# A change to a kernel

A Trainium2 kernel in raw Bass. Each change is traced through the code before it is run; then its result is given, and at the end why.

## The inputs

From the reference program:

~~~python
D_MODEL = 1024
BATCH = 1
SEQ = 1024
DEPTH = 1
DEC_BATCH = 1
DEC_SEQ = 1024
PAST_LEN = 128
GRID_W = 64
D_ATTN = D_MODEL // 2
HEAD_DIM = 64
N_Q_HEADS = D_ATTN // HEAD_DIM
N_KV_HEADS = 2
Q_PER_KV = N_Q_HEADS // N_KV_HEADS
KV_WIDTH = N_KV_HEADS * HEAD_DIM
Q_BLOCK = 128
ROPE_THETA = 10000.0
ROPE_SECTION = HEAD_DIM // 2
QK_EPS = 1e-6
D_LRU = D_MODEL - D_ATTN
N_LRU_HEADS = 8
LRU_HEAD_DIM = D_LRU // N_LRU_HEADS
CONV_WIDTH = 4
CONV_LEFT = CONV_WIDTH // 2
LRU_C = 8.0
D_MIX = D_ATTN + D_LRU
D_IN_PROJ = D_ATTN + 2 * KV_WIDTH + 2 * D_LRU
N_GROUPS = 4
EXPERTS_PER_GROUP = 4
N_EXPERTS = N_GROUPS * EXPERTS_PER_GROUP
TOP_K = 2
D_EXPERT = 256
LN_EPS = 1e-5
DEEPNORM_ALPHA = (2.0 * DEPTH) ** 0.25
DEEPNORM_BETA = (8.0 * DEPTH) ** -0.25
kernel_name = 'hymba_rglru_axial_gqa_hmoe_encoder'
~~~

The reference program's inputs, by name, type and shape:

~~~text
x_prompt: float32 [1, 1024, 1024]
x_sample: float32 [1, 1024, 1024]
ln_in_g: float32 [1024]
ln_in_b: float32 [1024]
w_in: float32 [1, 1024, 1792]
conv_w: float32 [1, 4, 512]
conv_b: float32 [1, 512]
lru_wa: float32 [1, 2, 8, 64, 64]
lru_ba: float32 [1, 2, 8, 64]
lru_wx: float32 [1, 2, 8, 64, 64]
lru_bx: float32 [1, 2, 8, 64]
lru_lambda: float32 [1, 2, 512]
q_norm_g: float32 [1, 64]
k_norm_g: float32 [1, 64]
attn_out_g: float32 [1, 512]
lru_out_g: float32 [1, 512]
w_out: float32 [1, 1024, 1024]
ln1_g: float32 [1, 1024]
ln1_b: float32 [1, 1024]
router_wg: float32 [1, 1024, 4]
router_bg: float32 [1, 4]
router_we: float32 [1, 1024, 4, 4]
router_be: float32 [1, 4, 4]
exp_w1: float32 [1, 16, 1024, 256]
exp_w3: float32 [1, 16, 1024, 256]
exp_w2: float32 [1, 16, 256, 1024]
ln2_g: float32 [1, 1024]
ln2_b: float32 [1, 1024]
~~~

## The kernel

This version passes the check below. Parts that the changes do not touch are left out, as marked.

~~~python
from contextlib import ExitStack, contextmanager
import concourse.bass as bass
from concourse import mybir
F32 = mybir.dt.float32
BF16 = mybir.dt.bfloat16
F32R = mybir.dt.float32r
I32 = mybir.dt.int32
U32 = mybir.dt.uint32
ALU = mybir.AluOpType
ACT = mybir.ActivationFunctionType
AX = mybir.AxisListType.X
P = 128
D = 1024
KD = D // P
SEQS = 2
SEQ = 1024
T = SEQS * SEQ
# ... lines 18 to 22 left out
HD = 64
NQ = 8
NKV = 2
# ... lines 26 to 37 left out
DE = 256
KE = DE // P
RW = G + NE
MT = 2 * NT + NE
# ... lines 42 to 50 left out
    def __init__(self, eng, sem, done=0):
        self.eng, self.sem, self.done, self.n = eng, sem, done, 0
# ... lines 53 to 56 left out
def rsqrt(dve, link, x, y, t, wide=False):
# ... lines 58 to 73 left out
def build(nc, x, ln_in_g, ln_in_b, w_in, conv_w, conv_b, lru_wa, lru_ba, lru_wx, lru_bx, lru_lambda,
# ... lines 75 to 80 left out
    h1_dram = nc.dram_tensor("h1_dram", (T + P, D), F32, kind="Internal").ap()
    sum_dram = nc.dram_tensor("sum_dram", (T + P, D), F32, kind="Internal").ap()
# ... lines 83 to 85 left out
    with ExitStack() as whole:
        sb = lambda n, s, d=F32: whole.enter_context(nc.sbuf_tensor(n, s, d))
        ident = sb("ident", [P, P])
        identr = sb("identr", [P, P], F32R)
        logits = sb("logits", [P, NT, RW])
        with ExitStack() as kept:
# ... lines 92 to 96 left out
            sem = kept.enter_context(semaphores(nc, "k_"))
# ... lines 98 to 115 left out
            attend(nc, w_out, attn_out_g, lru_out_g, ln1_g, ln1_b, router_wg, router_bg, router_we,
                   router_be, ident, k_hi, k_lo, v_all, lru_dram, lru_sums, h_dram, q_dram, h1_dram, sum_dram,
                   logits, wq_hi[:].rearrange("p k n -> p (k n)")[:, 0:NQ * P].rearrange("p (h t) -> p h t", h=NQ), q_in)
        sb = lambda n, s, d=F32: whole.enter_context(nc.sbuf_tensor(n, s, d))
        lists = sb("lists", [P, MT + 3], U32)
        gates = sb("gates", [P, MT])
        tile_expert = sb("tile_expert", [P, MT], I32)
        split_at = sb("split_at", [P, MT], I32)
        pair_live = sb("pair_live", [P, MT // 2], I32)
        last_tile = sb("last_tile", [P, 1], I32)
        tables = (lists, tile_expert, split_at, pair_live, last_tile)
        with ExitStack() as kept:
            sb = lambda n, s, d=F32: kept.enter_context(nc.sbuf_tensor(n, s, d))
            up_w = [sb(n, [P, 2, KD, 2 * DE], d) for n, d in (("up_raw", F32), ("up_hi", F32R), ("up_lo", F32R))]
            down_w = [sb(n, [P, 2, KE, D], d) for n, d in (("down_raw", F32), ("down_hi", F32R), ("down_lo", F32R))]
            route(nc, ident, logits, gates, *tables, exp_w1, exp_w3, exp_w2, up_w, down_w)
            with semaphores(nc, "s_") as sem:
# ... lines 133 to 141 stand in the diff
    def sem(name):
        held.append(nc.alloc_semaphore(prefix + name))
        return held[-1]
    yield sem
    nc.clear_and_free_semaphores(held)
    nc.all_engine_barrier()
def row(ap, n):
    return ap.rearrange("(o n) -> o n", o=1).broadcast_to([P, n])
def project_xy(nc, x, ln_g, ln_b, w_in, ident, identr, xc_dram, y_dram, k_hi, k_lo, v_all, wq_raw, wq_hi, raw, wq_lo,
               spare, h_dram, ht_hi_dram, ht_lo_dram, lru_vectors, lru_rows, quarter_decay, nhalf_decay):
    with ExitStack() as ctx:
        sb = lambda n, s, d=F32: ctx.enter_context(nc.sbuf_tensor(n, s, d))
        ps = lambda n, s, d=F32: ctx.enter_context(nc.psum_tensor(n, s, d))
        sem = ctx.enter_context(semaphores(nc, "a_"))
        NF = 2 * FT
        NB = 4
        BW = NF * P // NB
# ... lines 159 to 161 left out
        g_b = sb("ln_in_g_b", [P, D])
        b_b = sb("ln_in_b_b", [P, D])
# ... lines 164 to 189 left out
        x_in = [sem(f"x_tile_loaded{j}") for j in range(2)]
# ... lines 191 to 215 left out
        block = ctx.enter_context(nc.Block())
        @block.sync
        def _(sp):
            w_rows = w_in[0].rearrange("(k p) n -> p k n", p=P)[:, :, QKVW:QKVW + NF * P]
            def load_tile(t):
                sp.dma_start(xt[t % 2], x[t * P:(t + 1) * P, :]).then_inc(x_in[t % 2], 16)
            for t in range(2):
                load_tile(t)
            for b in range(NB):
                if b == 0:
                    sp.dma_start(g_b[:], row(ln_g, D)).then_inc(ln_sem, 16)
                    sp.dma_start(b_b[:], row(ln_b, D)).then_inc(ln_sem, 16)
# ... lines 228 to 243 left out
        def _(pool):
            pool.memset(ident[:], 0.0).then_inc(id_sem, 1)
# ... lines 246 to 248 left out
            for t in range(2, NT):
                pool.wait_ge(hg_done, t + 1)
                pool.tensor_tensor(ht[t % 2], ht[t % 2], b_b[:], ALU.add).then_inc(h_done, 1)
        @block.tensor
        def _(pe):
# ... lines 254 to 262 left out
            def project(c, f):
# ... lines 264 to 270 left out
                cols = slice(f * P, (f + 1) * P)
# ... lines 272 to 282 left out
        def _(act):
            def split(b):
                cols = slice(b * BW, (b + 1) * BW)
                act.wait_ge(w_in_sem[b], 16)
                act.activation(w_hi[:, :, cols], raw[:, :, cols], ACT.Copy).then_inc(hi_made, 1)
            def normalise(c):
                act.wait_ge(stats_done, c)
                for j in range(2):
                    act.activation(xt[j], xt[j], ACT.Identity, bias=shift[:, j:j + 1], scale=rstd[:, j:j + 1])\
                       .then_inc(xn_done, 1)
            def turn(c):
                u = c % 2
                for j in range(2):
# ... lines 296 to 300 left out
                    act.activation(t_hi[u][:, j], tps[j][:], ACT.Copy).then_inc(hi_done, 1)
# ... lines 302 to 311 left out
            def evict(c, f):
                n = NF * c + f
                if f < FT:
# ... lines 315 to 317 left out
                    act.activation(xw[:, f, HALO:HALO + CH], acc[f % ACCS][:, 0:CH], ACT.Copy).then_inc(acc_free, 1)
# ... lines 319 to 354 left out
            for c in range(NC):
                for f in range(NF):
# ... lines 357 to 371 left out
                    if c == NC - 1 and f < FT:
                        for k in (2 * f, 2 * f + 1):
# ... lines 374 to 377 left out
                            act.activation(wq_hi[:, k, :], wq_raw[:, k, :], ACT.Copy).then_inc(wq_made, 1)
# ... lines 379 to 388 left out
        def _(dve):
            link = Chain(dve, dve_link)
            dve.wait_ge(id_sem, 2)
            dve.tensor_copy(identr[:], ident[:]).then_inc(id_sem, 1)
            def split(f):
                cols = slice(f * P, (f + 1) * P)
# ... lines 395 to 397 left out
            def norms(c):
                for j in range(2):
                    dve.wait_ge(x_in[j], 16 * c + 16)
# ... lines 401 to 413 left out
            def whole_norm():
                dve.wait_ge(ln_sem, 32)
                for t in range(2):
                    dve.scalar_tensor_tensor(ht[t], xt[t], mv[:, t, 0:1], g_b[:], ALU.subtract, ALU.mult).then_inc(hg_done, 1)
                    dve.wait_ge(hg_done, t + 1)
                    dve.scalar_tensor_tensor(ht[t], ht[t], rstd[:, t:t + 1], b_b[:], ALU.mult, ALU.add).then_inc(h_done, 1)
            def gain(c):
                for j in range(2):
# ... lines 422 to 425 left out
                    dve.tensor_tensor(ht[j], xt[j], g_b[:], ALU.mult).then_inc(hg_done, 1)
            def turn(c, j):
# ... lines 428 to 511 left out
        for n, src in enumerate((lru_ba, lru_bx)):
# ... lines 513 to 515 left out
def qkv_lru(nc, raw, w_hi, w_lo, spare, q_g, k_g, rope, identr, ht_hi_dram, ht_lo_dram, k_hi, k_lo, v_all, q_dram,
            lru_wa, lru_wx, xc_dram, y_dram, lru_dram, gb, quarter_decay, nhalf_decay, lru_sums, q_in):
    with ExitStack() as ctx:
        sb = lambda n, s, d=F32: ctx.enter_context(nc.sbuf_tensor(n, s, d))
        ps = lambda n, s, d=F32: ctx.enter_context(nc.psum_tensor(n, s, d))
        sem = ctx.enter_context(semaphores(nc, "b_"))
# ... lines 522 to 524 left out
        TILES = [NT - 1, NT - 2] + list(range(NT - 2))
# ... lines 526 to 529 left out
        g_b = sb("qk_g_b", [P, 2, HD])
# ... lines 531 to 553 left out
        ones = sb("ones_b", [P, 2])
# ... lines 555 to 564 left out
        rows_in = sem("qk_rows_loaded")
        tab_in = sem("rope_loaded")
        c_in = [sem(f"tile_loaded{u}") for u in range(2)]
        tables = sem("rope_tables_made")
# ... lines 569 to 585 left out
        x_in = [sem(f"lru_x_loaded{j}") for j in range(2)]
# ... lines 587 to 598 left out
        ones_made = sem("ones_made_b")
        squared = sem("lru_squared")
        last_sums = sem("last_sums_done")
        block = ctx.enter_context(nc.Block())
# ... lines 603 to 605 left out
        def _(sp):
            def load_c(t):
# ... lines 608 to 610 left out
                for dst, src in ((c_hi, ht_hi_dram), (c_lo, ht_lo_dram)):
                    sp.dma_start(dst[u][:].rearrange("p k t -> p (k t)").bitcast(F32), src[TILES[t]]).then_inc(c_in[u], 16)
# ... lines 613 to 615 left out
            def load_x(n):
# ... lines 617 to 619 left out
                sp.dma_start(xc[n % 2][:], unit(xc_dram, n)).then_inc(x_in[n % 2], 16)
# ... lines 621 to 629 left out
            sp.dma_start(g_b[:, 0, :], row(q_g[0], HD)).then_inc(rows_in, 16)
            sp.dma_start(g_b[:, 1, :], row(k_g[0], HD)).then_inc(rows_in, 16)
# ... lines 632 to 658 left out
        def _(pe):
            def sums(n, out):
                pe.wait_ge(ones_made, 1)
# ... lines 662 to 679 left out
            def back(t, uses):
                u = t % 2
                pe.wait_ge(lo_done, t + 1)
                for use in (3 * t + part for part in uses):
                    if use >= 2:
                        pe.wait_ge(tr_free, use - 1)
                    for j in range(4):
                        if use < 3 * t + 2:
                            src = q_st[u][:, 4 * (use - 3 * t) + j]
                        else:
                            src = k_st[u][:, j // NKV, j % NKV]
                        last = pe.transpose(tr[use % 2][:, j, :], src.rearrange("p c d -> p (c d)"), identr[:])
                    last.then_inc(tr_done, 1)
            def gates(n, pair):
                s, f = UNITS[n]
                pe.wait_ge(x_in[n % 2], 16 * (n // 2) + 16)
# ... lines 696 to 718 left out
        def _(act):
# ... lines 720 to 724 left out
            def square(t, unit=None):
# ... lines 726 to 733 left out
                act.activation(xr[u], pj[u][:, 0:QKW], ACT.Copy).then_inc(copied, 1)
# ... lines 735 to 737 left out
            def split(t):
# ... lines 739 to 742 left out
                rows = by_head(rt[u])
# ... lines 744 to 753 left out
            def evict_k(t):
# ... lines 755 to 758 left out
                cols = slice(TILES[t] * P, (TILES[t] + 1) * P)
# ... lines 760 to 905 left out
        def _(pool):
# ... lines 907 to 935 left out
            def split(t):
                u = t % 2
                rows = by_head(rt[u])
# ... lines 939 to 951 left out
def attend(nc, w_out, attn_g, lru_g, ln_g, ln_b, router_wg, router_bg, router_we, router_be, ident,
           k_hi, k_lo, v_all, lru_dram, lru_sums, h_dram, q_dram, h1_dram, sum_dram, logits, first_q, q_in):
    with ExitStack() as ctx:
        sb = lambda n, s, d=F32: ctx.enter_context(nc.sbuf_tensor("d_" + n, s, d))
        ps = lambda n, s, d=F32: ctx.enter_context(nc.psum_tensor("d_" + n, s, d))
        sem = ctx.enter_context(semaphores(nc, "d_"))
# ... lines 958 to 962 left out
        g_b = sb("ln1_g_b", [P, D])
        b_b = sb("ln1_b_b", [P, D])
# ... lines 965 to 971 left out
        ones = sb("ones", [P, 2])
# ... lines 973 to 1004 left out
        rows_in = sem("rows_loaded_d")
        out_g_in = sem("out_g_loaded")
        raw_in = [sem(f"wo_raw_loaded{j}") for j in range(2)]
        ones_made = sem("ones_made")
# ... lines 1009 to 1047 left out
        block = ctx.enter_context(nc.Block())
# ... lines 1049 to 1120 left out
        def _(pe):
# ... lines 1122 to 1165 left out
            def project_to(out, first_k, half):
                for k in range(FT):
                    kk = first_k + k
                    cols = slice(half * 512, (half + 1) * 512)
# ... lines 1170 to 1178 left out
            def turn(src, first_k):
                turn_to(m_ps, src, first_k).then_inc(m_done, 1)
# ... lines 1181 to 1184 left out
            def aux(t, u, h, post, late):
# ... lines 1186 to 1191 left out
                if not has:
                    pe.sem_inc(m_done, 1)
                    pe.sem_inc(m_free, 1)
# ... lines 1195 to 1214 left out
                if h == 7:
                    pe.wait_ge(rows_in, 96)
# ... lines 1217 to 1226 left out
            project_to(s_ps[0][:, 512:D], FT, 1).then_inc(lru_proj, 1)
# ... lines 1228 to 1232 left out
            for n, src in enumerate((h1, s_t[1])):
                for half in range(2):
# ... lines 1235 to 1239 left out
                    turn_to(flat[half], src, half * FT).then_inc(turned, 1)
# ... lines 1241 to 1245 left out
        def _(act):
            act.sem_inc(xn_done, 1)
            act.activation(vs[:, :, :, 0], v_all[:].rearrange("p t (g d) -> p t g d", g=NKV), ACT.Copy).then_inc(vh_made, 1)
# ... lines 1249 to 1254 left out
            def read_o(t, i):
                act.wait_ge(ot_done, PAIRS * t + i + 1)
                need(act, back_done, PAIRS * t + i)
                act.activation(ot[:], ot_ps[:, 0:2 * P], ACT.Copy).then_inc(ots_done, 1)
            def head(t, u, s, h, nxt, post, beside):
# ... lines 1260 to 1265 left out
                for c in range(2):
                    act.wait_ge(tr_done[c], n + 1)
                    act.activation(pt_hi[:, c * HALF:(c + 1) * HALF, h % 2], pt_ps[c][:], ACT.Copy).then_inc(pth_done[c], 1)
                if nxt[0]:
                    exp(*nxt[0])
                if not post:
                    act.wait_ge(raw_in[h % 2], 16 * (h // 2 + 1))
                    act.wait_ge(out_g_in, 32)
                    act.activation(w_hi[:, h, :], raw[h % 2][:], ACT.Copy, scale=out_g[:, h:h + 1]).then_inc(hi_made, 1)
                beside()
            def aux(t, u, h, post, late):
# ... lines 1277 to 1284 left out
                if h in (3, 5) and late:
                    part = slice(0, FT) if h == 3 else slice(FT, KD)
                    act.wait_ge(m_done, NQ * t + h + 1)
                    act.activation(h1t[:, part], m_ps[:].rearrange("p (k t) -> p k t", k=FT), ACT.Copy).then_inc(m_free, 1)
                if h == 7:
                    act.wait_ge(y_in, 16 * t + 16)
                    act.wait_ge(m_done, NQ * t + 7)
                    act.activation(m_hi[:, FT:KD], yt[:], ACT.Copy).then_inc(yh_done, 1)
# ... lines 1293 to 1295 left out
            act.activation(m_hi[:, 0:FT], m_ps[:].rearrange("p (k t) -> p k t", k=FT), ACT.Copy).then_inc(mh_done, 1)
# ... lines 1297 to 1299 left out
            for n in range(2):
                if n:
                    act.wait_ge(routed, 1)
                for half in range(2):
                    act.wait_ge(turned, 2 * n + half + 1)
                    out = m_ps[:].rearrange("p (k t) -> p k t", k=FT) if half == 0 else pt_ps[0][:]
                    act.activation(h1t[:, half * FT:(half + 1) * FT], out, ACT.Copy).then_inc(h1t_read, 1)
        @block.vector
        def _(dve):
            dve.memset(ones[:], 1.0).then_inc(ones_made, 1)
            dve.memset(var[:], 1.0).then_inc(ones_made, 1)
            dve.tensor_tensor(fold[:], ident[:, 0:HD], ident[:, HD:2 * HD], ALU.add).then_inc(ones_made, 1)
            dve.wait_ge(ones_made, 3)
# ... lines 1313 to 1463 left out
        def _(pool):
            def affine(t, u):
# ... lines 1466 to 1468 left out
                for half in range(2):
                    part = slice(half * 512, (half + 1) * 512)
                    pool.tensor_tensor(h1[:, part], s_t[u][:, part], g_b[:, part], ALU.mult).then_inc(hg_done, 1)
                    pool.wait_ge(hg_done, 2 * t + half + 3)
                    pool.tensor_tensor(h1[:, part], h1[:, part], b_b[:, part], ALU.add).then_inc(h1_done, 1)
            pool.sem_inc(hg_done, 2)
            pool.wait_ge(rows_in, 96)
# ... lines 1476 to 1479 left out
def load_expert(sp, exp_w1, exp_w3, exp_w2, up_raw, down_raw, e, b, loaded):
    part = lambda w: w[0][bass.ds(e, 1)].rearrange("o (k p) n -> p (o k) n", p=P)
    sp.dma_start(up_raw[:, b, :, 0:DE], part(exp_w1)).then_inc(loaded, 16)
    sp.dma_start(up_raw[:, b, :, DE:2 * DE], part(exp_w3)).then_inc(loaded, 16)
    sp.dma_start(down_raw[:, b], part(exp_w2)).then_inc(loaded, 16)
def route(nc, ident, logits, gates, lists, tile_expert, split_at, pair_live, last_tile,
          exp_w1, exp_w3, exp_w2, up_w, down_w):
    with ExitStack() as ctx:
        sb = lambda n, s, d=F32: ctx.enter_context(nc.sbuf_tensor("r_" + n, s, d))
        sem = ctx.enter_context(semaphores(nc, "r_"))
# ... lines 1490 to 1512 left out
        ones = sb("ones", [P, P], BF16)
# ... lines 1514 to 1568 left out
        counted = sem("counted")
        vals_done = sem("token_values_done")
        pairs_hot = sem("pairs_hot")
        spread = sem("numbers_spread")
# ... lines 1573 to 1576 left out
        block = ctx.enter_context(nc.Block())
        @block.gpsimd
        def _(pool):
# ... lines 1580 to 1582 left out
            pool.memset(ones[:], 1.0).then_inc(made, 1)
# ... lines 1584 to 1610 left out
        def _(act):
# ... lines 1612 to 1614 left out
            act.activation(lanes[:], lane_f[:].unsqueeze(2).broadcast_to([P, P, PAIRS]), ACT.Copy).then_inc(spread, 1)
            act.wait_ge(gap_done, 1)
            act.activation(x2[:], gap[:], ACT.Exp).then_inc(x2_done, 1)
            act.activation(tiles[:], tile_f[:].unsqueeze(2).broadcast_to([P, MT, PAIRS]), ACT.Copy).then_inc(spread, 1)
            act.wait_ge(w_in[0], 48)
            for w in (up_w, down_w):
                act.activation(w[1][:, 0], w[0][:, 0], ACT.Copy).then_inc(hi_made, 1)
            act.wait_ge(hi_made, 2)
        @block.vector
        def _(dve):
# ... lines 1625 to 1686 left out
            dve.wait_ge(spread, 2)
# ... lines 1688 to 1717 left out
            link(dve.tensor_copy(lists[:, 0:MT], found[:]))
            link(dve.tensor_copy(gates[:], list_ps[:, 4]))
            link(dve.tensor_tensor(gates[:], gates[:], list_ps[:, 3], ALU.add))
            link(dve.tensor_tensor(gates[:], gates[:], list_ps[:, 2], ALU.add))
        @block.tensor
        def _(pe):
# ... lines 1724 to 1727 left out
            pe.matmul(tot_ps[:].rearrange("p (e t) -> p e t", e=NE), ones[:], m, start=True, stop=True).then_inc(counted, 1)
            pe.wait_ge(zeroed, 1)
            for n in range(KEPT_BUSY):
                pe.matmul(busy_ps[:], ones[:], busy[:], start=True, stop=True)
            for n in range(PAIRS):
# ... lines 1733 to 1744 stand in the diff
        UP_POOL = 3
        DOWN_POOL = 1
        up_raw, up_hi, up_lo = up_w
        down_raw, down_hi, down_lo = down_w
        ix = [sb(f"ix{u}", [P, 1], U32) for u in range(2)]
        xg = [sb(f"xg{u}", [P, D]) for u in range(2)]
# ... lines 1751 to 1758 left out
        yt = [sb(f"yt{u}", [P, D]) for u in range(2)]
# ... lines 1760 to 1765 left out
        x_in = [sem(f"rows_gathered{u}") for u in range(2)]
# ... lines 1767 to 1776 left out
        xl_done = [sem(f"xt_lo_done{c}") for c in range(2)]
# ... lines 1778 to 1780 left out
        h_done = sem("hid_transposed")
        hh_done = sem("ht_hi_done")
        hl_done = sem("ht_lo_done")
        y_done = [sem(f"y_done{c}") for c in range(2)]
# ... lines 1785 to 1791 stand in the diff
            return eng.value_load(tile_expert[0:1, bass.ds(j, 1)], min_val=0, max_val=NE - 1)
        def beside_first_tile(eng, j, split):
            flag = eng.value_load(split_at[0:1, bass.ds(j, 1)], min_val=0, max_val=1)
            with eng.If(flag > 0):
                split(eng.value_load(tile_expert[0:1, bass.ds(j, 1)], min_val=0, max_val=NE - 2) + 1)
# ... lines 1797 to 1799 left out
        def make_up_lo(eng, e, i, made):
            rows = slice(i * (KD // UP_PARTS), (i + 1) * (KD // UP_PARTS))
            eng.wait_ge(up_hi_made, UP_PARTS * e + i + 1)
            eng.nop(nofuse=True)
            eng.tensor_tensor(buffer(up_lo, e, rows), buffer(up_raw, e, rows), buffer(up_hi, e, rows).bitcast(F32),
                              ALU.subtract).then_inc(made, 1)
        def make_down_lo(eng, e, k, made):
            row_k = slice(k, k + 1)
# ... lines 1808 to 1811 left out
        def run_tiles(eng, begin, ahead, split_first, up, turn, down, turn_hid, split_rest, last_down=None):
            def tile(j, u, is_first=False):
                begin(j, u)
                if split_first:
                    beside_first_tile(eng, j, split_first)
                up(j, u)
                turn(j + 1, 1 - u)
                ahead(j + 3, 1 - u)
                if not is_first:
                    down(j - 1, 1 - u)
                turn_hid(j, u)
                if split_rest:
                    beside_first_tile(eng, j, split_rest)
            last = eng.value_load(last_tile[0:1, 0:1], min_val=1, max_val=MT - 1)
            last_expert = expert_of(eng, last) if last_down else None
            turn(0, 0)
            ahead(2, 0)
            tile(0, 0, is_first=True)
            tile(1, 1)
            def pair(n, then=None):
                flag = eng.value_load(pair_live[0:1, bass.ds(n, 1)], min_val=0, max_val=1)
                with eng.If(flag > 0):
                    for u in range(2):
                        tile(2 * n + u, u)
                    if then:
                        then()
            pair(1)
            with eng.Fori(1, MT // 4) as n:
                pair(2 * n, lambda: pair(2 * n + 1))
            if last_down:
                last_down(last, 1, last_expert)
            else:
                down(last, 1)
            return last
        def skip(j, u):
# ... lines 1847 to 1852 stand in the diff
                for b in range(2):
                    sp.wait_ge(w_in[b], 48 * n + 48)
                    sp.sem_inc(w_ready, 1)
                    for made, parts in lo_parts:
                        sp.wait_ge(made, parts * (2 * n + b + 1))
                        sp.nop(nofuse=True)
                    load_expert(sp, exp_w1, exp_w3, exp_w2, up_raw, down_raw, 2 * n + 2 + b, b, w_in[b])
            for b in range(2):
                sp.wait_ge(w_in[b], 48 * (NE // 2))
                sp.sem_inc(w_ready, 1)
            last = sp.value_load(last_tile[0:1, 0:1], min_val=1, max_val=MT - 1)
            sp.wait_ge(y_added, 16 * last + 16)
            sp.nop(nofuse=True)
            for t in range(EARLY):
                sp.dma_start(first_rows[t], sum_dram[t * P:(t + 1) * P, :]).then_inc(rows_in[t], 16)
        @block.gpsimd
        def _(pool):
            def ahead(j, u):
                pool.wait_ge(ix_done, j + 1)
                pool.nop(nofuse=True)
                pool.indirect_dma_start(xg[u][:], None, h1_dram, bass.IndirectOffsetOnAxis(ix[u][:, 0:1], 0))\
                    .then_inc(x_in[u], 16)
# ... lines 1875 to 1877 left out
            def down(j, u):
                pool.wait_ge(gate_done, j + 1)
                pool.nop(nofuse=True)
                pool.wait_ge(yt_done[0], j + 2)
                pool.nop(nofuse=True)
                pool.wait_ge(yt_done[1], j + 2)
                pool.nop(nofuse=True)
                need(pool, y_added, 16 * j)
                pool.nop(nofuse=True)
                pool.indirect_dma_start(sum_dram, bass.IndirectOffsetOnAxis(sx[u][:, 0:1], 0), yt[u][:], None,
# ... lines 1888 to 1891 left out
            last = run_tiles(pool, skip, ahead, None, skip, skip, down, skip, split_rest)
            pool.wait_ge(y_added, 16 * last + 16)
            pool.nop(nofuse=True)
            pool.wait_ge(x_in[1], 8 * last + 24)
# ... lines 1896 to 1901 stand in the diff
                pe.wait_ge(x_in[u], 8 * (j - u) + 16)
                for c in range(2):
                    pe.wait_ge(xl_done[c], j + 1)
                    for i in range(HALF):
                        k = c * HALF + i
                        last = pe.transpose(t_ps[c][:, i, :], xg[u][:, k * P:(k + 1) * P], ident[:])
                    last.then_inc(t_done[c], 1)
            def up(j, u):
# ... lines 1910 to 1912 left out
                for k in range(KD):
                    if k % HALF == 0:
                        pe.wait_ge(xl_done[k // HALF], j + 2)
                    w = [buffer(part, e, slice(k, k + 1)).rearrange("p o n -> p (o n)") for part in (up_hi, up_lo)]
                    last = three_pass(pe, a_ps[:], (xt_hi[u][:, k, :], xt_lo[u][:, k, :]), w, k == 0, k == KD - 1)
                last.then_inc(a_done, 1)
            def turn_hid(j, u):
                pe.wait_ge(hid_done, j + 2)
                pe.wait_ge(hl_done, j + 1)
                for k in range(KE):
                    last = pe.transpose(h_ps[:, k, :], hid[:, k * P:(k + 1) * P], ident[:])
                last.then_inc(h_done, 1)
            def down(j, u):
                down_with(j, u, expert_of(pe, j))
            def down_with(j, u, e):
# ... lines 1928 to 1930 left out
                for c in range(2):
                    pe.wait_ge(yt_done[c], j + 1)
                    for k in range(KE):
                        w = [buffer(part, e, slice(k, k + 1)).rearrange("p o n -> p (o n)")[:, c * 512:(c + 1) * 512]
# ... lines 1935 to 1941 stand in the diff
            act.sem_inc(up_hi_made, UP_PARTS)
            act.sem_inc(down_hi_made, DOWN_PARTS)
            for c in range(2):
                act.sem_inc(yt_done[c], 1)
            def split_up(e, parts):
                for i in parts:
                    rows = slice(i * (KD // UP_PARTS), (i + 1) * (KD // UP_PARTS))
                    act.wait_ge(go, 1)
                    act.activation(buffer(up_hi, e, rows), buffer(up_raw, e, rows), ACT.Copy).then_inc(up_hi_made, 1)
# ... lines 1951 to 1953 left out
            def split_rest(e):
                for k in range(DOWN_PARTS):
                    act.wait_ge(go, 1)
                    act.activation(buffer(down_hi, e, slice(k, k + 1)), buffer(down_raw, e, slice(k, k + 1)), ACT.Copy)\
# ... lines 1958 to 1961 left out
            def up(j, u):
# ... lines 1963 to 1965 left out
            def turn(j, u):
                for c in range(2):
                    act.wait_ge(t_done[c], j + 1)
                    act.activation(xt_hi[u][:, c * HALF:(c + 1) * HALF], t_ps[c][:], ACT.Copy).then_inc(xh_done[c], 1)
            def down(j, u):
                act.wait_ge(gate_done, j + 1)
                for c in range(2):
                    act.wait_ge(y_done[c], j + 1)
                    act.activation(yt[u][:, c * 512:(c + 1) * 512], y_ps[c][:], ACT.Copy, scale=gate[u][:, 0:1])\
                       .then_inc(yt_done[c], 1)
            def turn_hid(j, u):
                act.wait_ge(h_done, j + 1)
                act.activation(ht_hi[:], h_ps[:], ACT.Copy).then_inc(hh_done, 1)
            run_tiles(act, begin, skip, split_first, up, turn, down, turn_hid, split_rest)
        @block.vector
        def _(dve):
            dve.sem_inc(a_done, 1)
            dve.sem_inc(hid_done, 1)
            dve.sem_inc(hl_done, 1)
            for c in range(2):
                dve.sem_inc(xl_done[c], 1)
            def index(j, u):
                dve.nop(nofuse=True)
                dve.tensor_copy(ix[u][:], lists[:, bass.ds(j, 1)]).then_inc(ix_done, 1)
# ... lines 1990 to 2000 left out
            def up(j, u):
                dve.wait_ge(sg_done, j + 1)
                dve.tensor_tensor(hid[:], sg[:], a_ps[:, DE:2 * DE], ALU.mult).then_inc(hid_done, 1)
            def turn(j, u):
                for c in range(2):
                    part = slice(c * HALF, (c + 1) * HALF)
                    dve.wait_ge(xh_done[c], j + 1)
                    dve.tensor_tensor(xt_lo[u][:, part], t_ps[c][:], xt_hi[u][:, part].bitcast(F32), ALU.subtract)\
                       .then_inc(xl_done[c], 1)
            def turn_hid(j, u):
                dve.wait_ge(hh_done, j + 1)
                dve.tensor_tensor(ht_lo[:], h_ps[:], ht_hi[:].bitcast(F32), ALU.subtract).then_inc(hl_done, 1)
                need(dve, y_added, 16 * (j - 1))
                dve.nop(nofuse=True)
# ... lines 2015 to 2029 stand in the diff
        NG = len(SIZES)
        POOL_GAIN = (0, 1, 2)
        DVE_ALL = (7, 11, 14, 15)
        ACT_SUMS = (4, 5)
# ... lines 2034 to 2045 stand in the diff
        small = [ctx.enter_context(nc.psum_tensor(f"c_small{j}", [P, 8, GT], F32)) for j in range(2)]
        mv = [s[:, 0:2, :].rearrange("p m n -> p (m n)").rearrange("p (n m) -> p n m", m=2) for s in small]
        nhalf, tmp = [[s[:, m, :] for s in small] for m in (2, 3)]
        guess = sb("guess", [P, GT])
        rstd = [sb(f"rstd{g}", [P, GT]) for g in range(NG)]
        shift = [sb(f"shift{g}", [P, GT]) for g in range(NG)]
        less_mean = [sb(f"less_mean{g}", [P, GT]) for g in range(NG)]
        total = [sb(f"total{g}", [P, GT]) for g in range(NG)]
# ... lines 2054 to 2060 stand in the diff
        pool_gain = sem("pool_gain_done")
        dve_link = sem("dve_link")
        mv_done = sem("mean_var_done")
        root_done = sem("root_done")
        ln_done = sem("stats_done")
        xn_done = sem("normalised")
        xg_done = sem("gain_done")
        o_done = sem("out_done")
        own_gain = sem("dve_gain_done")
        total_done = sem("total_done")
        mean_done = sem("less_mean_done")
# ... lines 2072 to 2080 stand in the diff
                if t in DVE_ALL:
                    sp.wait_ge(own_done, DVE_ALL.index(t) + 1)
                else:
                    sp.wait_ge(o_done, ON_ACT.index(t) + 1)
                sp.dma_start(out[t * P:(t + 1) * P, :], x[t]).then_inc(stored, 16)
# ... lines 2086 to 2092 stand in the diff
                    cols = slice(512 * half, 512 * half + 512)
                    pe.matmul(wide[n][:, cols], ones[:], rows[n][:, cols], start=True, stop=True).then_inc(spread, 1)
        @block.vector
        def _(dve):
            link = Chain(dve, dve_link)
            def moments(g):
                j = g % 2
                for i in range(SIZES[g]):
                    t = FIRSTS[g] + i
                    dve.wait_ge(x_in[t], 16)
# ... lines 2103 to 2108 left out
            def norm(g):
# ... lines 2110 to 2130 left out
            def gain(g):
                for t in range(FIRSTS[g], FIRSTS[g] + SIZES[g]):
                    if t in SHARED:
                        dve.wait_ge(spread, 2)
                        dve.wait_ge(xn_done, ON_ACT.index(t) + 1)
                        dve.tensor_tensor(x[t], x[t], wide[0][:], ALU.mult).then_inc(xg_done, 1)
            def whole(g):
                for t in range(FIRSTS[g], FIRSTS[g] + SIZES[g]):
                    if t in DVE_ALL:
                        n, i = DVE_ALL.index(t), t - FIRSTS[g]
                        dve.wait_ge(spread, 4)
                        dve.wait_ge(ln_done, g + 1)
                        dve.scalar_tensor_tensor(x[t], x[t], less_mean[g][:, i:i + 1], wide[0][:], ALU.add, ALU.mult)\
                           .then_inc(own_gain, 1)
# ... lines 2145 to 2151 stand in the diff
            norm(0)
            norm(1)
            for g in range(NG):
                gain(g)
                if g + 2 < NG and g + 2 not in ACT_SUMS:
                    moments(g + 2)
                whole(g)
                if g + 2 < NG:
# ... lines 2160 to 2167 stand in the diff
                    act.wait_ge(ln_done, g - 1)
                if g in ACT_SUMS:
                    act.wait_ge(sums_done, FIRSTS[g] - FIRSTS[ACT_SUMS[0]] + n)
                    act.activation(root[j][:, 0:n], spread_sum[g][:, 0:n], ACT.Sqrt, bias=eps[:], scale=1.0 / D)\
# ... lines 2172 to 2175 left out
            def sums(t):
                g = ACT_SUMS[0] if t < FIRSTS[ACT_SUMS[1]] else ACT_SUMS[1]
                n, i = t - FIRSTS[ACT_SUMS[0]], t - FIRSTS[g]
                act.wait_ge(x_in[t], 16)
                if n:
                    act.wait_ge(sums_done, n)
                act.activation(junk[:], x[t], ACT.Copy, accum_out=total[g][:, i:i + 1]).then_inc(total_done, 1)
                act.wait_ge(total_done, n + 1)
                act.activation(less_mean[g][:, i:i + 1], total[g][:, i:i + 1], ACT.Copy, scale=-1.0 / D).then_inc(mean_done, 1)
# ... lines 2185 to 2187 left out
            def normalise(g):
                act.wait_ge(ln_done, g + 1)
                for i in range(SIZES[g]):
                    t = FIRSTS[g] + i
                    if t in DVE_ALL:
# ... lines 2193 to 2209 stand in the diff
            normalise(2)
            take_root(3)
            sums(13)
            sums(14)
            normalise(3)
            take_root(4)
            sums(15)
            normalise(4)
            take_root(5)
            normalise(5)
        @block.gpsimd
        def _(pool):
            for t in ON_ACT:
                if t in POOL_GAIN:
                    pool.wait_ge(kept_done, 2)
                    pool.wait_ge(xn_done, ON_ACT.index(t) + 1)
                    pool.tensor_tensor(x[t], x[t], g_b[:], ALU.mult).then_inc(pool_gain, 1)
                    pool.wait_ge(pool_gain, POOL_GAIN.index(t) + 1)
                    pool.wait_ge(kept_done, 4)
                else:
                    pool.wait_ge(xg_done, SHARED.index(t) + 1)
                pool.tensor_tensor(x[t], x[t], b_b[:], ALU.add).then_inc(o_done, 1)
# ... lines 2232 to 2236 left out
    grid_w, theta, half = 64, 10000.0, HD // 4
# ... lines 2238 to 2262 left out
~~~

## The check

Each version is built for the chip and then run in the instruction-level simulator with its race detector on. The run must end, and the outputs must be finite and agree with the reference within bounds. A version can fail by a data race, a semaphore race, a deadlock, NaN or inf, wrong values, a read of memory that it has not written, or a refusal by the build. The simulator fills memory that was never written with NaN and refuses most reads of bytes that still belong to an earlier tile.

## Change 1, to the kernel above

~~~diff
--- before.py
+++ after.py
@@ -133,9 +133,15 @@
                 rows_in = [sem(f"sum_rows_loaded{t}") for t in range(NT)]
                 first_rows = [up_w[0][:, b, 2 * k:2 * k + 2, :].rearrange("p k n -> p (k n)")
                               for b in range(2) for k in range(KD // 2)]
-                experts(nc, exp_w1, exp_w3, exp_w2, up_w, down_w, ident, gates, *tables, h1_dram, sum_dram,
-                        first_rows, rows_in)
-                combine(nc, ln2_g[0], ln2_b[0], sum_dram, out, first_rows, rows_in)
+                norm_rows = [sb(n, [1, D]) for n in ("c_g_row", "c_b_row")]
+                norm_ones = sb("c_ones", [1, P])
+                norm_kept = [sb(n, [P, D]) for n in ("c_g_b", "c_b_b")]
+                all_added, norm_in, norm_made = [sem(n) for n in ("all_rows_added", "norm_rows_loaded", "norm_ones_made")]
+                norm = (norm_rows, norm_ones, norm_in, norm_made)
+                with semaphores(nc, "e_") as e_sem, semaphores(nc, "c_") as c_sem, nc.Block() as block:
+                    experts(nc, e_sem, block, exp_w1, exp_w3, exp_w2, up_w, down_w, ident, gates, *tables, h1_dram,
+                            sum_dram, first_rows, rows_in, all_added, ln2_g[0], ln2_b[0], norm)
+                    combine(nc, c_sem, block, sum_dram, out, first_rows, rows_in, all_added, norm, norm_kept)
 @contextmanager
 def semaphores(nc, prefix):
     held = []
@@ -1733,12 +1739,11 @@
                 pe.wait_ge(pairs_hot, (n * PARTS // PAIRS + 1) * (1 + VALS))
                 last = pe.matmul(list_ps[:], hot_lane[:, :, n], val_tile[:, :, :, n], start=n == 0, stop=n == PAIRS - 1)
             last.then_inc(listed, 1)
-def experts(nc, exp_w1, exp_w3, exp_w2, up_w, down_w, ident, gates, lists, tile_expert, split_at, pair_live, last_tile,
-            h1_dram, sum_dram, first_rows, rows_in):
+def experts(nc, sem, block, exp_w1, exp_w3, exp_w2, up_w, down_w, ident, gates, lists, tile_expert, split_at, pair_live, last_tile,
+            h1_dram, sum_dram, first_rows, rows_in, all_added, ln_g, ln_b, norm):
     with ExitStack() as ctx:
         sb = lambda n, s, d=F32: ctx.enter_context(nc.sbuf_tensor("e_" + n, s, d))
         ps = lambda n, s, d=F32: ctx.enter_context(nc.psum_tensor("e_" + n, s, d))
-        sem = ctx.enter_context(semaphores(nc, "e_"))
         HALF = KD // 2
         UP_PARTS = 4
         DOWN_PARTS = KE
@@ -1785,7 +1790,6 @@
         yt_done = [sem(f"yt_done{c}") for c in range(2)]
         gate_done = sem("gate_ready")
         y_added = sem("y_added")
-        block = ctx.enter_context(nc.Block())
         def buffer(w, e, rows):
             return w[:, bass.ds(e % 2, 1), rows, :].rearrange("p o k n -> p (o k) n")
         def expert_of(eng, j):
@@ -1847,6 +1851,9 @@
             pass
         @block.sync
         def _(sp):
+            rows, ones, norm_in, norm_made = norm
+            for n, src in enumerate((ln_g, ln_b)):
+                sp.dma_start(rows[n][:], src.rearrange("(o n) -> o n", o=1)).then_inc(norm_in, 16)
             for b in range(2):
                 sp.sem_inc(w_in[b], 48)
             with sp.Fori(0, NE // 2 - 1) as n:
@@ -1896,6 +1903,7 @@
             pool.nop(nofuse=True)
             pool.wait_ge(x_in[0], 8 * last + 40)
             pool.nop(nofuse=True)
+            pool.sem_inc(all_added, 1)
         @block.tensor
         def _(pe):
             def turn(j, u):
@@ -1935,7 +1943,12 @@
                              for part in (down_hi, down_lo)]
                         last = three_pass(pe, y_ps[c][:], (ht_hi[:, k, :], ht_lo[:, k, :]), w, k == 0, k == KE - 1)
                     last.then_inc(y_done[c], 1)
-            run_tiles(pe, skip, skip, None, up, turn, down, turn_hid, None, down_with)
+            last = run_tiles(pe, skip, skip, None, up, turn, down, turn_hid, None, down_with)
+            for c in range(2):
+                pe.wait_ge(yt_done[c], last + 2)
+                pe.nop(nofuse=True)
+                pe.wait_ge(xl_done[c], last + 3)
+                pe.nop(nofuse=True)
         @block.scalar
         def _(act):
             act.sem_inc(go, 1)
@@ -2015,15 +2028,15 @@
                 dve.tensor_copy(gate[u][:], gates[:, bass.ds(j, 1)])
                 dve.nop(nofuse=True)
                 dve.tensor_copy(sx[u][:], lists[:, bass.ds(j, 1)]).then_inc(gate_done, 1)
+            dve.memset(norm[1][:], 1.0).then_inc(norm[3], 1)
             index(0, 0)
             index(1, 1)
             split_first(0)
             split_rest(0)
             run_tiles(dve, skip, ahead, split_first, up, turn, skip, turn_hid, split_rest)
-def combine(nc, ln_g, ln_b, sum_dram, out, first_rows, x_in):
+def combine(nc, sem, block, sum_dram, out, first_rows, x_in, all_added, norm, kept):
     with ExitStack() as ctx:
         sb = lambda n, s, d=F32: ctx.enter_context(nc.sbuf_tensor("c_" + n, s, d))
-        sem = ctx.enter_context(semaphores(nc, "c_"))
         SIZES = (2, 2, 4, 4, 2, 2)
         GT = max(SIZES)
         FIRSTS = [sum(SIZES[:g]) for g in range(len(SIZES))]
@@ -2034,12 +2047,10 @@
         ON_ACT = [t for t in range(NT) if t not in DVE_ALL]
         SHARED = [t for t in ON_ACT if t not in POOL_GAIN]
         STORES = (0, 1, 2, 3, 4, 7, 5, 6, 8, 11, 9, 10, 12, 14, 13, 15)
-        rows = [sb(n, [1, D]) for n in ("g_row", "b_row")]
-        ones = sb("ones", [1, P])
         eps = sb("eps", [P, 1])
         warm = sb("warm", [P, 1])
-        g_b = sb("g_b", [P, D])
-        b_b = sb("b_b", [P, D])
+        rows, ones, rows_in, ones_made = norm
+        g_b, b_b = kept
         x = first_rows + [sb(f"x{t}", [P, D])[:] for t in range(len(first_rows), NT)]
         stats = [sb(f"stats{j}", [P, GT, 12]) for j in range(2)]
         root = [sb(f"root{j}", [P, GT]) for j in range(2)]
@@ -2054,7 +2065,6 @@
         spread_sum = [sb(f"spread_sum{g}", [P, GT]) for g in range(NG)]
         junk = sb("junk", [P, D])
         wide = [ctx.enter_context(nc.psum_tensor("c_" + n, [P, D], F32)) for n in ("g_wide", "b_wide")]
-        rows_in = sem("rows_loaded")
         consts = sem("constants_made")
         spread = sem("rows_spread")
         kept_done = sem("rows_in_sbuf")
@@ -2072,9 +2082,9 @@
         sums_done = sem("sums_done")
         own_done = sem("dve_out_done")
         stored = sem("stored")
-        block = ctx.enter_context(nc.Block())
         @block.sync
         def _(sp):
+            sp.wait_ge(all_added, 1)
             for t in range(EARLY, NT):
                 sp.dma_start(x[t], sum_dram[t * P:(t + 1) * P, :]).then_inc(x_in[t], 16)
             for t in STORES:
@@ -2086,7 +2096,7 @@
             sp.wait_ge(stored, 16 * NT)
         @block.tensor
         def _(pe):
-            pe.wait_ge(consts, 2)
+            pe.wait_ge(ones_made, 1)
             pe.wait_ge(rows_in, 32)
             for n in range(2):
                 for half in range(2):
@@ -2145,7 +2155,7 @@
                         dve.wait_ge(own_gain, n + 1)
                         dve.scalar_tensor_tensor(x[t], x[t], rstd[g][:, i:i + 1], wide[1][:], ALU.mult, ALU.add)\
                            .then_inc(own_done, 1)
-            dve.memset(ones[:], 1.0).then_inc(consts, 1)
+            dve.wait_ge(all_added, 1)
             dve.memset(eps[:], LN_EPS / ALPHA ** 2).then_inc(consts, 1)
             moments(0)
             moments(1)
@@ -2160,8 +2170,6 @@
                     norm(g + 2)
         @block.scalar
         def _(act):
-            act.dma_start(rows[0][:], ln_g.rearrange("(o n) -> o n", o=1)).then_inc(rows_in, 16)
-            act.dma_start(rows[1][:], ln_b.rearrange("(o n) -> o n", o=1)).then_inc(rows_in, 16)
             def take_root(g):
                 j, n = g % 2, SIZES[g]
                 if g >= 2:
@@ -2193,17 +2201,17 @@
                         continue
                     act.activation(x[t], x[t], ACT.Identity, bias=shift[g][:, i:i + 1], scale=rstd[g][:, i:i + 1])\
                        .then_inc(xn_done, 1)
-            act.wait_ge(consts, 2)
+            for n, kept_row in enumerate((g_b, b_b)):
+                for half in range(2):
+                    cols = slice(512 * half, 512 * half + 512)
+                    act.wait_ge(spread, 2 * n + half + 1)
+                    act.activation(kept_row[:, cols], wide[n][:, cols], ACT.Copy).then_inc(kept_done, 1)
+            act.wait_ge(all_added, 1)
+            act.wait_ge(consts, 1)
             act.activation(warm[:], eps[:], ACT.Sqrt)
             take_root(0)
             take_root(1)
-            for n, kept in enumerate((g_b, b_b)):
-                for half in range(2):
-                    cols = slice(512 * half, 512 * half + 512)
-                    act.wait_ge(spread, 2 * n + half + 1)
-                    act.activation(kept[:, cols], wide[n][:, cols], ACT.Copy).then_inc(kept_done, 1)
-                if n == 0:
-                    normalise(0)
+            normalise(0)
             normalise(1)
             take_root(2)
             sums(12)
~~~

### Trace

1. The diff, hunk by hunk.
- Caller: SBUF `c_g_row`, `c_b_row`, `c_ones`, `c_g_b`, `c_b_b` move to the `kept` stack. Semaphores `all_added`, `norm_in`, `norm_made` are new. One `nc.Block()` now holds `experts` and `combine`.
- `experts` signature, its semaphores and its own Block: now passed in.
- `experts` sync: two row DMAs on `norm_in`, moved from scalar.
- `experts` gpsimd: `pool.sem_inc(all_added, 1)` at the end.
- `experts` tensor: waits on `yt_done[c]` and `xl_done[c]` after the tiles.
- `experts` vector: memset of `norm[1]`, inc `norm_made`.
- `combine`: local rows, ones, `g_b`, `b_b`, `rows_in` and Block removed. Sync, vector and scalar wait on `all_added`; tensor waits on `ones_made`. `consts` now counts 1.
- `combine` scalar: the wide-to-`kept` copies move ahead of the square roots, and `normalise(0)` comes after both roots.

2. Central question: the `ExitStack` of `experts` closes before `combine` allocates, so `c_` SBUF and PSUM can cover `e_` bytes, and no block boundary separates the users. Each engine's first access to such bytes needs an order after the last `e_` accesses to them, its own included.

3. Count of `all_added`. One increment on gpsimd, and every wait is `>= 1`. It follows `y_added >= 16*last+16`, `x_in[1] >= 8*last+24` and `x_in[0] >= 8*last+40`. With `last = 1`, gathers run for j = 0..4: odd 1, 3 give 32 = 8+24, and even 0, 2, 4 give 48 = 8+40. With `last = 5`: odd 1, 3, 5, 7 give 64 = 40+24, and even 0, 2, 4, 6, 8 give 80 = 40+40. With `last = 47`: even 0..50 is 26 gathers, 416 = 376+40. Every gather into `xg` has landed, and every scatter out of `yt` has completed. The DMA waits use the full multiples of 16 that the Trainium skill requires on its DMA page.

4. Are the compute accesses to `e_` SBUF behind `all_added`? The last scatter waited for `gate_done >= last+1` and `yt_done[c] >= last+2`. ACT's last `yt` copies wait for `y_done[c] >= last+1`, so the PE has finished `down(last)`, and its matmuls complete in program order. That covers PE reads of `xg`, `xt_hi`, `xt_lo`, `hid` and `ht`. ACT's last `e_` accesses are those same `yt` copies.

5. DVE writes `xt_lo` for tile `last+1`, which no `up` consumes. Is that write behind the flag? In `tile(last)` DVE performs `turn(last+1)` and then `turn_hid(last)`, which ends with the `sx` copy that increments `gate_done`. The Trainium skill calls the VectorE queue strict FIFO. Unguarded completion also matters: the printed `gate[u]` copy carries no increment and ACT reads it after the later `sx` increment, so this check accepts completion of an earlier DVE instruction through a later one. Between the `xt_lo` write and the `sx` copy there is also a wait on `hh_done`. ACT's `xt_hi` write for `last+1` precedes it through `xh_done`. Ordered.

6. First covering writes in `combine`. SP loads `x[8..15]` after `sp.wait_ge(all_added, 1)`. DVE memsets `eps` after its wait. ACT writes `warm` and `root` after its wait. Earlier ACT work writes only `g_b` and `b_b`, which live in `kept` and cannot cover `e_` tensors. Pool writes only `x[t]`, after `xn_done`. `first_rows` lie in `up_raw`, and the loads of them in `experts` and the `y_added` wait are unchanged.

7. PSUM. The PE does not wait on `all_added`; it writes `wide` after its own four waits. Values: `yt_done[c]` starts at 1 and gains one per `down` 0..last, final `last+2`; `xl_done[c]` starts at 1 and gains one per `turn` 0..last+1, final `last+3`. For `last = 1`: 3 and 4; turns 0, 1, 2 give 1+3 = 4. For `last = 47`: 49 and 50. Both waits are attainable and need the last increment.

8. Banks by reader. `y_ps`: ACT, closed by `yt_done`. `t_ps`: ACT then DVE, closed by `xl_done`, since DVE waited on `xh_done`. `a_ps`: DVE's `hid` read follows `sg_done`, and `pe.wait_ge(hid_done, j + 2)` in `turn_hid(last)` closes it. `h_ps`: DVE reads it for `ht_lo`. The PE's wait before `down_with` is in lines left out; independently, the scatter's `gate_done` is later than that DVE read, but the PE does not wait on the scatter. `down_with(last)` reads `ht_lo`, which requires `hl_done`; the hidden lines are unchanged and no printed line opposes that.

9. `small` in PSUM, written by DVE after `all_added`: PE transposes and matmuls of `experts` are finished by step 4. Could PE still write `wide` beside it? That overlap existed before, when `moments` also had no wait on `spread`; each `wide` half is a whole bank since one matmul output fits one bank, and two banks plus four is six. No shared bank is forced.

10. ACT reads and DVE reads of `wide` in one bank would be a collision. DVE's first `wide` read is `gain(0)` or `gain(1)`: tiles 0..2 are in `POOL_GAIN`, so tile 3 is first, and waits for `xn_done >= 4`. That comes from `normalise(1)`, after all four ACT copies. `whole(2)` waits for `ln_done >= 3`, after `take_root(2)`, later still. ACT reading half 0 while PE writes half 1 touches different banks. Closed.

11. New operands. `c_g_row` and `c_b_row` are written by SP DMAs, 16 each, and PE waits for 32. `c_ones` is written by the DVE memset, and PE waits for `ones_made >= 1`. `eps`: ACT waits for `consts >= 1`, whose only printed increment is the eps memset; any other `consts` use in unseen lines cannot be judged. The matmul shapes are unchanged.

12. Deadlock? PE's end waits depend on ACT and DVE tile work, which precedes their `combine` parts. ACT waits for `spread`, then `all_added`; Pool's tail depends on DMAs already issued and on `yt_done`. SP waits for `y_added` before `all_added`. DVE waits for `all_added` before moments, and ACT's roots need DVE moments, while DVE's `norm` needs roots 0 and 1, both taken before `normalise(0)`. `take_root(0)` and `take_root(1)` have no `ln_done` wait. Pool needs `kept_done >= 2`, produced earlier now. No cycle.

13. Values. `xn_done` still counts tiles in `ON_ACT` order, as `normalise(0)` precedes `normalise(1)`. Pool's b-add waits `kept_done >= 4`. `sum_dram` reads follow all scatters.

14. Space, with experts live beside the moved tensors: weights 3 x 32768 + 3 x 16384 = 147456; moved 2 x 4096 + 512 + 2 x 4096 = 16896; `xg` and `yt` 16384; `xt_hi` and `xt_lo` about 16384 by their indexing; `hid`, `sg`, `ht` about 4096; long-lived tables about 3000. About 204200 of about 212,800 bytes. Some declarations are left out, but the printed sum fits by over 8 KiB. PSUM peak stays at six banks.

15. Semaphores: exit order is Block, then `c_`, `e_`, `s_`, so clears follow the block. Live semaphores come to fewer than the 256 on the core, of which some are reserved. Two functions per engine in one Block append in program order if the builder allows it; no printed line refuses it.

16. Weighing. The riskiest new access is PE's write to `wide` over expert PSUM while ACT may still read `y_ps`; `pe.wait_ge(yt_done[c], last + 2)` closes it. For SBUF, `all_added` closes the aliasing. No fault is found; the remaining risk is in unseen lines and double registration on one Block. The forecast is a pass.

Verdict before the run: it passes the check (chance of passing: 82 in 100).

### Result

The version passed the check.

## Why change 1 passed

A near version failed with a data race:

~~~text
RaceCondition: Single-core race (core 0)
WRITE(c_g_row) without proper synchronization with prior op READ(e_ix0) that updates e_rows_gathered0 to 368, but this WRITE only waited on e_rows_gathered0 >= 352 since its last clear or decrement (160 increments before that are not counted). The current op is SDMA packets on HWDGE queue of Activation (qActDynamicHW) engines 0 (#64 on engine 0).
[cut]
~~~

From that version to this one (the hunks that bear on the fault; 6 others are left out):

~~~diff
--- before.py
+++ after.py
@@ -134,8 +134,13 @@
                 first_rows = [up_w[0][:, b, 2 * k:2 * k + 2, :].rearrange("p k n -> p (k n)")
                               for b in range(2) for k in range(KD // 2)]
-                with semaphores(nc, "e_") as sem, nc.Block() as block:
-                    experts(nc, sem, block, exp_w1, exp_w3, exp_w2, up_w, down_w, ident, gates, *tables, h1_dram, sum_dram,
-                            first_rows, rows_in)
-                    combine(nc, block, ln2_g[0], ln2_b[0], sum_dram, out, first_rows, rows_in)
+                norm_rows = [sb(n, [1, D]) for n in ("c_g_row", "c_b_row")]
+                norm_ones = sb("c_ones", [1, P])
+                norm_kept = [sb(n, [P, D]) for n in ("c_g_b", "c_b_b")]
+                all_added, norm_in, norm_made = [sem(n) for n in ("all_rows_added", "norm_rows_loaded", "norm_ones_made")]
+                norm = (norm_rows, norm_ones, norm_in, norm_made)
+                with semaphores(nc, "e_") as e_sem, semaphores(nc, "c_") as c_sem, nc.Block() as block:
+                    experts(nc, e_sem, block, exp_w1, exp_w3, exp_w2, up_w, down_w, ident, gates, *tables, h1_dram,
+                            sum_dram, first_rows, rows_in, all_added, ln2_g[0], ln2_b[0], norm)
+                    combine(nc, c_sem, block, sum_dram, out, first_rows, rows_in, all_added, norm, norm_kept)
 @contextmanager
 def semaphores(nc, prefix):
@@ -1847,4 +1852,7 @@
         @block.sync
         def _(sp):
+            rows, ones, norm_in, norm_made = norm
+            for n, src in enumerate((ln_g, ln_b)):
+                sp.dma_start(rows[n][:], src.rearrange("(o n) -> o n", o=1)).then_inc(norm_in, 16)
             for b in range(2):
                 sp.sem_inc(w_in[b], 48)
@@ -1896,4 +1904,5 @@
             pool.wait_ge(x_in[0], 8 * last + 40)
             pool.nop(nofuse=True)
+            pool.sem_inc(all_added, 1)
         @block.tensor
         def _(pe):
@@ -2034,10 +2048,8 @@
         SHARED = [t for t in ON_ACT if t not in POOL_GAIN]
         STORES = (0, 1, 2, 3, 4, 7, 5, 6, 8, 11, 9, 10, 12, 14, 13, 15)
-        rows = [sb(n, [1, D]) for n in ("g_row", "b_row")]
-        ones = sb("ones", [1, P])
         eps = sb("eps", [P, 1])
         warm = sb("warm", [P, 1])
-        g_b = sb("g_b", [P, D])
-        b_b = sb("b_b", [P, D])
+        rows, ones, rows_in, ones_made = norm
+        g_b, b_b = kept
         x = first_rows + [sb(f"x{t}", [P, D])[:] for t in range(len(first_rows), NT)]
         stats = [sb(f"stats{j}", [P, GT, 12]) for j in range(2)]
@@ -2074,4 +2085,5 @@
         @block.sync
         def _(sp):
+            sp.wait_ge(all_added, 1)
             for t in range(EARLY, NT):
                 sp.dma_start(x[t], sum_dram[t * P:(t + 1) * P, :]).then_inc(x_in[t], 16)
@@ -2144,5 +2156,5 @@
                         dve.scalar_tensor_tensor(x[t], x[t], rstd[g][:, i:i + 1], wide[1][:], ALU.mult, ALU.add)\
                            .then_inc(own_done, 1)
-            dve.memset(ones[:], 1.0).then_inc(consts, 1)
+            dve.wait_ge(all_added, 1)
             dve.memset(eps[:], LN_EPS / ALPHA ** 2).then_inc(consts, 1)
             moments(0)
@@ -2159,6 +2171,4 @@
         @block.scalar
         def _(act):
-            act.dma_start(rows[0][:], ln_g.rearrange("(o n) -> o n", o=1)).then_inc(rows_in, 16)
-            act.dma_start(rows[1][:], ln_b.rearrange("(o n) -> o n", o=1)).then_inc(rows_in, 16)
             def take_root(g):
                 j, n = g % 2, SIZES[g]
@@ -2192,15 +2202,15 @@
                     act.activation(x[t], x[t], ACT.Identity, bias=shift[g][:, i:i + 1], scale=rstd[g][:, i:i + 1])\
                        .then_inc(xn_done, 1)
-            act.wait_ge(consts, 2)
+            for n, kept_row in enumerate((g_b, b_b)):
+                for half in range(2):
+                    cols = slice(512 * half, 512 * half + 512)
+                    act.wait_ge(spread, 2 * n + half + 1)
+                    act.activation(kept_row[:, cols], wide[n][:, cols], ACT.Copy).then_inc(kept_done, 1)
+            act.wait_ge(all_added, 1)
+            act.wait_ge(consts, 1)
             act.activation(warm[:], eps[:], ACT.Sqrt)
             take_root(0)
             take_root(1)
-            for n, kept in enumerate((g_b, b_b)):
-                for half in range(2):
-                    cols = slice(512 * half, 512 * half + 512)
-                    act.wait_ge(spread, 2 * n + half + 1)
-                    act.activation(kept[:, cols], wide[n][:, cols], ACT.Copy).then_inc(kept_done, 1)
-                if n == 0:
-                    normalise(0)
+            normalise(0)
             normalise(1)
             take_root(2)
~~~

The riskiest point is the reuse of bytes. `experts` leaves its `ExitStack` before `combine` allocates, and one `nc.Block()` now holds both, so `c_` tensors can cover `e_` bytes with no block boundary between their users.

The near version allocated `rows` inside `combine` and loaded them with `act.dma_start(rows[0][:], ...)`, with no wait before it. The message reports WRITE(c_g_row) against READ(e_ix0), the index read of a gather. Its 368 equals `8 * last + 40` for last = 41, which Pool's `pool.wait_ge(x_in[0], 8 * last + 40)` meets. The 352 equals PE's `8 * (j - u) + 16` at j = 42, likely the wait that ACT's knowledge rests on. The gather of tile 44 was therefore not covered: (44/2 + 1) * 16 = 368.

Here `c_g_row` is allocated in `kept`, beside the live `e_` tensors, so its early DMA covers none of them. `eps`, `warm` and `x[8]` onward still may. `pool.sem_inc(all_added, 1)` follows Pool's waits for every gather and scatter, and SP, DVE and ACT wait for it before they write any of those bytes; ACT's earlier copies go only to `g_b` and `b_b` in `kept`. PE writes `wide` only after its waits on `yt_done[c]` and `xl_done[c]`.

The rule comes from the message: a write over reused bytes must be ordered after the earlier read is done, here by a wait for the increment that marks it as done.

The trace in hindsight. The forecast was right. Steps 3 and 6 decided it for SBUF, and step 7 for PSUM. Step 3's sums recount: 32 and 48 at last = 1, 416 at last = 47, and the formula gives the message's 368 at last = 41. It names `xg` and `yt` only; the same completion also covers the gather's read of `ix`, the access the message names. 
Step 14 totals only the `experts` phase; `combine`, with eight `x` tiles and `junk`, comes slightly higher, about 205300 bytes, and still fits.
Steps 8, 11 and 12 lean on left-out lines, and step 15 on the builder accepting two functions per engine. The pass settles these for the checker, not for a chip.

To carry over. When two phases with separate allocation stacks are merged into one block, check that each engine's or DMA's first write to possibly reused bytes is ordered after every earlier access to those bytes (for those that a gather touches, after the last prefetch gather's completion, its index read included), or uses bytes allocated outside both stacks.
